# Staging of the adaLN modulation products in a small scratch block during the attention loop, with one copy into `mod` per trip

A Trainium2 kernel in raw Bass, reviewed for correctness before it was run.

## The reference

~~~python
import jax, jax.numpy as jnp
from jax import lax
import numpy as np
D_MODEL = 1024
BATCH = 1
SEQ = 256
DEPTH = 1
DEC_BATCH = 1
DEC_SEQ = 1024
PAST_LEN = 256
GRID_W = 64
HEAD_DIM = 64
D_A = 512
H_A = D_A // HEAD_DIM
D_B = 512
H_B = D_B // HEAD_DIM
R_DECAY = 64
R_ICLR = 64
R_GATE = 128
WIN_ROWS = 8
WIN_COLS = 16
D_FF = 2816
N_MOD = 6
D_IN = 3 * D_A + R_DECAY + R_ICLR + R_GATE + 3 * D_B + 2 * D_MODEL
EPS = 1e-6
GN_EPS = 64e-5
DECAY_SCALE = 0.606531
NEG_INF = -1e30
Q_BLOCK = 128
ATTN_SCALE = HEAD_DIM ** -0.5
kernel_name = "hybrid_rwkv7_natten_prefix_denoise_step"
def rmsnorm(x, g):
    xf = x.astype(jnp.float32)
    y = xf * lax.rsqrt(jnp.mean(xf * xf, axis=-1, keepdims=True) + EPS)
    return (y * g.astype(jnp.float32)).astype(x.dtype)
def modulation(cond, w_ada, b_ada):
    m = jax.nn.silu(cond) @ w_ada + b_ada
    return jnp.split(m[..., None, :], N_MOD, axis=-1)
def dwconv3(x, w):
    xp = jnp.pad(x, ((0, 0), (1, 1), (0, 0)))
    return xp[:, :-2] * w[0] + xp[:, 1:-1] * w[1] + xp[:, 2:] * w[2]
def heads(x, n_heads):
    b, t, _ = x.shape
    return x.reshape(b, t, n_heads, HEAD_DIM).transpose(0, 2, 1, 3)
def merge_heads(x):
    b, h, t, d = x.shape
    return x.transpose(0, 2, 1, 3).reshape(b, t, h * d)
def to_scan(t):
    t = jnp.stack([t[:, :, 0], jnp.flip(t[:, :, 1], axis=1)], axis=2)
    b, n = t.shape[:2]
    return t.reshape(b, n, 2, H_A, HEAD_DIM).transpose(1, 0, 2, 3, 4)
def from_scan(y):
    y = y.transpose(1, 0, 2, 3, 4)
    return y[:, :, 0] + jnp.flip(y[:, :, 1], axis=1)
def rwkv_scan(s0, r, w, a, b, k, v):
    def step(s, inp):
        r_t, w_t, a_t, b_t, k_t, v_t = inp
        sa = jnp.einsum('bdhvk,bdhk->bdhv', s, a_t)
        s = s * w_t[..., None, :] + sa[..., None] * b_t[..., None, :] + v_t[..., None] * k_t[..., None, :]
        return s, jnp.einsum('bdhvk,bdhk->bdhv', s, r_t)
    s_fin, y = lax.scan(step, s0, (r, w, a, b, k, v))
    return y, s_fin
def rwkv_branch(r, k, v, xw, xa, xg, s0, lp):
    out_dtype = r.dtype
    r, k, v, xw, xa, xg = [t.astype(jnp.float32) for t in (r, k, v, xw, xa, xg)]
    b, n, _ = r.shape
    decay = jnp.exp(-DECAY_SCALE * jax.nn.sigmoid(
        lp['decay_w0'] + jnp.einsum('btr,drc->btdc', jnp.tanh(xw), lp['decay_up'])))
    iclr = jax.nn.sigmoid(lp['iclr_a0'] + jnp.einsum('btr,drc->btdc', xa, lp['iclr_up']))
    kk = (k * lp['k_k']).reshape(b, n, H_A, HEAD_DIM)
    kk = kk / jnp.maximum(jnp.linalg.norm(kk, axis=-1, keepdims=True), 1e-12)
    kk = kk.reshape(b, n, D_A)
    k_dir = k[:, :, None] * (1.0 + (iclr - 1.0) * lp['k_a'])
    both = lambda t: jnp.broadcast_to(t[:, :, None], (b, n, 2, D_A))
    y, s_fin = rwkv_scan(s0, to_scan(both(r)), to_scan(decay), to_scan(both(-kk)),
                         to_scan(both(kk) * iclr), to_scan(k_dir), to_scan(both(v)))
    y = from_scan(y)
    mu = jnp.mean(y, axis=-1, keepdims=True)
    var = jnp.mean(jnp.square(y - mu), axis=-1, keepdims=True)
    y = ((y - mu) * lax.rsqrt(var + GN_EPS)).reshape(b, n, D_A) * lp['gn_w'] + lp['gn_b']
    rh, kh, vh = (t.reshape(b, n, H_A, HEAD_DIM) for t in (r, k, v))
    bonus = (jnp.sum(rh * kh * lp['r_k'], axis=-1, keepdims=True) * vh).reshape(b, n, D_A)
    g = jax.nn.sigmoid(xg) @ lp['gate_up']
    return ((y + bonus) * g).astype(out_dtype), s_fin
def context_attention(q, k, v):
    b, h, n, d = q.shape
    qb = q.reshape(b, h, n // Q_BLOCK, Q_BLOCK, d).transpose(2, 0, 1, 3, 4)
    def block(qi):
        s = jnp.einsum('bhqd,bhkd->bhqk', qi, k).astype(jnp.float32) * ATTN_SCALE
        p = jax.nn.softmax(s, axis=-1).astype(v.dtype)
        return jnp.einsum('bhqk,bhkd->bhqd', p, v)
    o = lax.map(block, qb)
    return o.transpose(1, 2, 0, 3, 4).reshape(b, h, n, d)
def neighbourhood_attention(q, k, v, k_ctx, v_ctx, rel_bias):
    b, h, n, d = q.shape
    rows = n // GRID_W
    kh = min(WIN_ROWS, rows)
    qg = q.reshape(b, h, rows, GRID_W, d)
    kg = k.reshape(b, h, rows, GRID_W, d)
    vg = v.reshape(b, h, rows, GRID_W, d)
    col = jnp.arange(GRID_W)
    col_start = jnp.clip(col - WIN_COLS // 2, 0, GRID_W - WIN_COLS)
    col_ok = (col[None, :] >= col_start[:, None]) & (col[None, :] < col_start[:, None] + WIN_COLS)
    dc = jnp.clip(col[None, :] - col[:, None], -(WIN_COLS - 1), WIN_COLS - 1) + (WIN_COLS - 1)
    row_off = jnp.arange(kh)
    def row_block(r):
        r0 = jnp.clip(r - kh // 2, 0, rows - kh)
        qr = lax.dynamic_index_in_dim(qg, r, axis=2, keepdims=False)
        kr = lax.dynamic_slice_in_dim(kg, r0, kh, axis=2)
        vr = lax.dynamic_slice_in_dim(vg, r0, kh, axis=2)
        dr = r0 + row_off - r + (WIN_ROWS - 1)
        bias = rel_bias[:, dr[:, None, None], dc[None]]
        s_win = jnp.einsum('bhqd,bhrkd->bhqrk', qr, kr).astype(jnp.float32) * ATTN_SCALE
        s_win = s_win + bias.transpose(0, 2, 1, 3).astype(jnp.float32)[None]
        s_win = jnp.where(col_ok[:, None, :], s_win, NEG_INF).reshape(b, h, GRID_W, kh * GRID_W)
        s_ctx = jnp.einsum('bhqd,bhld->bhql', qr, k_ctx).astype(jnp.float32) * ATTN_SCALE
        p = jax.nn.softmax(jnp.concatenate([s_win, s_ctx], axis=-1), axis=-1).astype(v.dtype)
        o = jnp.einsum('bhqn,bhnd->bhqd', p[..., :kh * GRID_W], vr.reshape(b, h, kh * GRID_W, d))
        return o + jnp.einsum('bhql,bhld->bhqd', p[..., kh * GRID_W:], v_ctx)
    o = lax.map(row_block, jnp.arange(rows))
    return o.transpose(1, 2, 0, 3, 4).reshape(b, h, n, d)
def conv_ffn(h, lp):
    u, gte = jnp.split(h @ lp['w_ffn_up'], 2, axis=-1)
    u = dwconv3(u, lp['conv_ffn'])
    return (jax.nn.gelu(u) * gte) @ lp['w_ffn_down']
def layer(x, cond, lp, ctx=None):
    sh1, sc1, g1, sh2, sc2, g2 = modulation(cond, lp['w_ada'], lp['b_ada'])
    h = rmsnorm(x, lp['norm1_g']) * (1 + sc1) + sh1
    z = h @ lp['w_in']
    r, k, v = jnp.split(dwconv3(z[..., :3 * D_A], lp['conv_rkv']), 3, axis=-1)
    splits = np.cumsum([R_DECAY, R_ICLR, R_GATE, D_B, D_B, D_B, D_MODEL]).tolist()
    xw, xa, xg, qb, kb, vb, ga, gb = jnp.split(z[..., 3 * D_A:], splits, axis=-1)
    qb, kb, vb = heads(qb, H_B), heads(kb, H_B), heads(vb, H_B)
    if ctx is None:
        s0 = jnp.zeros((x.shape[0], 2, H_A, HEAD_DIM, HEAD_DIM), jnp.float32)
        y_b = context_attention(qb, kb, vb)
    else:
        k_ctx, v_ctx, s0 = ctx
        y_b = neighbourhood_attention(qb, kb, vb, k_ctx, v_ctx, lp['rel_bias'])
    y_a, s_fin = rwkv_branch(r, k, v, xw, xa, xg, s0.astype(jnp.float32), lp)
    mixed = jax.nn.sigmoid(ga) * (y_a @ lp['w_out_a']) + jax.nn.sigmoid(gb) * (merge_heads(y_b) @ lp['w_out_b'])
    x = x + g1 * (mixed @ lp['w_out'])
    h2 = rmsnorm(x, lp['norm2_g']) * (1 + sc2) + sh2
    x = x + g2 * conv_ffn(h2, lp)
    if ctx is None:
        return x, kb, vb, s_fin
    return x
def setup_inputs(seed: int = 0) -> dict:
    key = jax.random.key(seed)
    ks = jax.random.split(key, 31)
    nrm = lambda i, shape, scale=1.0: scale * jax.random.normal(ks[i], shape, jnp.float32)
    conv_center = jnp.array([0.0, 1.0, 0.0], jnp.float32)[None, :, None]
    return {
        'x_prompt': nrm(0, (BATCH, SEQ, D_MODEL)),
        'x_sample': nrm(1, (DEC_BATCH, DEC_SEQ, D_MODEL)),
        'c': nrm(2, (DEC_BATCH, D_MODEL)),
        'cache_k': nrm(3, (DEC_BATCH, DEPTH, H_B, PAST_LEN, HEAD_DIM)),
        'cache_v': nrm(4, (DEC_BATCH, DEPTH, H_B, PAST_LEN, HEAD_DIM)),
        'state_rwkv': nrm(5, (DEC_BATCH, DEPTH, 2, H_A, HEAD_DIM, HEAD_DIM), 0.5),
        'c_ctx': nrm(6, (D_MODEL,)),
        'norm1_g': 1.0 + nrm(7, (DEPTH, D_MODEL), 0.02),
        'norm2_g': 1.0 + nrm(8, (DEPTH, D_MODEL), 0.02),
        'w_ada': nrm(9, (DEPTH, D_MODEL, N_MOD * D_MODEL), 0.5 * D_MODEL ** -0.5),
        'b_ada': nrm(10, (DEPTH, N_MOD * D_MODEL), 0.01),
        'w_in': nrm(11, (DEPTH, D_MODEL, D_IN), D_MODEL ** -0.5),
        'conv_rkv': conv_center + nrm(12, (DEPTH, 3, 3 * D_A), 0.3),
        'decay_w0': nrm(13, (DEPTH, 2, D_A), 0.5),
        'decay_up': nrm(14, (DEPTH, 2, R_DECAY, D_A), 0.5 * R_DECAY ** -0.5),
        'iclr_a0': nrm(15, (DEPTH, 2, D_A), 0.5),
        'iclr_up': nrm(16, (DEPTH, 2, R_ICLR, D_A), 0.5 * R_ICLR ** -0.5),
        'gate_up': nrm(17, (DEPTH, R_GATE, D_A), R_GATE ** -0.5),
        'k_k': 0.85 + nrm(18, (DEPTH, D_A), 0.1),
        'k_a': 1.0 + nrm(19, (DEPTH, D_A), 0.1),
        'r_k': nrm(20, (DEPTH, H_A, HEAD_DIM), 0.5),
        'gn_w': 1.0 + nrm(21, (DEPTH, D_A), 0.02),
        'gn_b': nrm(22, (DEPTH, D_A), 0.01),
        'rel_bias': nrm(23, (DEPTH, H_B, 2 * WIN_ROWS - 1, 2 * WIN_COLS - 1), 0.5),
        'w_out_a': nrm(24, (DEPTH, D_A, D_MODEL), D_A ** -0.5),
        'w_out_b': nrm(25, (DEPTH, D_B, D_MODEL), D_B ** -0.5),
        'w_out': nrm(26, (DEPTH, D_MODEL, D_MODEL), D_MODEL ** -0.5),
        'w_ffn_up': nrm(27, (DEPTH, D_MODEL, 2 * D_FF), D_MODEL ** -0.5),
        'conv_ffn': conv_center + nrm(28, (DEPTH, 3, D_FF), 0.3),
        'w_ffn_down': nrm(29, (DEPTH, D_FF, D_MODEL), D_FF ** -0.5),
        'norm_f_g': 1.0 + nrm(30, (D_MODEL,), 0.02),
    }
def reference(x_prompt, x_sample, c, cache_k, cache_v, state_rwkv, c_ctx,
              norm1_g, norm2_g, w_ada, b_ada, w_in, conv_rkv, decay_w0, decay_up,
              iclr_a0, iclr_up, gate_up, k_k, k_a, r_k, gn_w, gn_b, rel_bias,
              w_out_a, w_out_b, w_out, w_ffn_up, conv_ffn, w_ffn_down, norm_f_g):
    params = {
        'norm1_g': norm1_g, 'norm2_g': norm2_g, 'w_ada': w_ada, 'b_ada': b_ada,
        'w_in': w_in, 'conv_rkv': conv_rkv, 'decay_w0': decay_w0, 'decay_up': decay_up,
        'iclr_a0': iclr_a0, 'iclr_up': iclr_up, 'gate_up': gate_up, 'k_k': k_k,
        'k_a': k_a, 'r_k': r_k, 'gn_w': gn_w, 'gn_b': gn_b, 'rel_bias': rel_bias,
        'w_out_a': w_out_a, 'w_out_b': w_out_b, 'w_out': w_out, 'w_ffn_up': w_ffn_up,
        'conv_ffn': conv_ffn, 'w_ffn_down': w_ffn_down,
    }
    xp, xs = x_prompt, x_sample
    new_k, new_v, new_s = [], [], []
    for l in range(DEPTH):
        lp = {name: arr[l] for name, arr in params.items()}
        xp, k_l, v_l, s_l = layer(xp, c_ctx, lp)
        new_k.append(k_l)
        new_v.append(v_l)
        new_s.append(s_l)
        xs = layer(xs, c, lp, (cache_k[:, l], cache_v[:, l], state_rwkv[:, l]))
    y_prompt = rmsnorm(xp, norm_f_g)
    y_sample = rmsnorm(xs, norm_f_g)
    new_cache_k = jnp.stack(new_k, axis=1)
    new_cache_v = jnp.stack(new_v, axis=1)
    new_state_rwkv = jnp.stack(new_s, axis=1)
    return (y_prompt, y_sample, new_cache_k, new_cache_v, new_state_rwkv)
_drawn_inputs = setup_inputs
def setup_inputs(seed=0):
    import zlib
    import numpy as np
    out = dict(_drawn_inputs(seed))
    spreads = {}
    factors = {'cache_k': 52.024,
     'cache_v': 43.92,
     'state_rwkv': 8.0,
     'norm2_g': 8.0,
     'k_k': 11.069,
     'gn_w': 33.308,
     'gn_b': 63.964,
     'rel_bias': 58.749,
     'norm_f_g': 2.749}
    for name, (base, spread) in spreads.items():
        noise = np.random.default_rng([zlib.crc32(name.encode()), seed]).standard_normal(out[name].shape)
        drawn = base * np.exp(spread * noise) if base else spread * noise
        out[name] = __import__('jax').numpy.asarray(drawn.astype(out[name].dtype))
    for name, factor in factors.items():
        out[name] = (out[name] * factor).astype(out[name].dtype)
    return out
~~~

## The kernel before

This version passed the check below.

Parts that the change does not touch are left out, as marked.

~~~python
import concourse.bass as bass
from concourse import mybir
from concourse.alu_op_type import AluOpType as ALU
from contextlib import ExitStack, contextmanager
import numpy as np
F32 = mybir.dt.float32
F32R = mybir.dt.float32r
ACT = mybir.ActivationFunctionType
AX = mybir.AxisListType
P = 128
D = 1024
KB = D // P
CTX, LAT = 256, 1024
T = CTX + LAT
TB = T // P
HD = 64
NP = 4
DFF = 2816
FB = DFF // P
GRID = 64
ROWS = LAT // GRID
WIN_R, WIN_C = 8, 16
NDR = 2 * WIN_R - 1
NDC = 2 * WIN_C - 1
EPS, GN_EPS = 1e-6, 64e-5
KAPPA = 0.606531
SCALE = HD ** -0.5
NEG = -1e30
C = 64
NC_CTX, NC = CTX // C, T // C
LEVELS = [1, 2, 4, 8, 16, 32]
SEGS = [(0, 256), (256, 512), (768, 512)]
B_Q, B_K, B_V, B_GA, B_GB = 14, 18, 22, 26, 34
PARAMS = {}
# ... lines 35 to 37 left out
N_PARAMS = sum(n for _, n in PARAMS.values())
CONSTS = {}
# ... lines 40 to 42 left out
N_CONSTS = sum(n for _, n in CONSTS.values())
# ... lines 44 to 76 left out
class Steps:
# ... lines 78 to 82 left out
    def settle(self):
        self.eng.wait_ge(self.sem, self.base + self.n)
    def link(self, ins):
        self.step(ins)
        self.settle()
    @contextmanager
    def loop(self, first, last, per):
        before = self.n
        with self.eng.Fori(first, last) as i:
            self.base, self.n = (i - first) * per + before, 0
            yield i
# ... lines 94 to 97 left out
def build(nc, dram):
    ctx = ExitStack()
    with ctx:
        def sem(name):
            return ctx.enter_context(nc.semaphore(name))
        WORDS = 53200
        MEMORY_AT = -(-nc.sbuf_base // 32) * 32
        placed = []
        PS = ctx.enter_context(nc.psum_tensor("PS", [P, 8, 512], F32))
# ... lines 107 to 125 left out
        prm = keep(N_PARAMS)
        mod = keep(48, 2)
        gsc1 = keep(KB, 2)
        gsc2 = keep(KB, 2)
        tokstat = keep(2, TB)
        eps_c = keep(2)
        FREE = keep.at
# ... lines 133 to 151 left out
        RING = WORDS - 6 * KB * P
# ... lines 153 to 157 left out
        s1 = Space(FREE)
        hH = s1(KB, T, dtype=F32R)
        ybT = s1(NP, T)
        AFTER_YB = s1.at
        LO_AT = AFTER_YB + 12 * T
        h_full = view(LO_AT, KB, T)
        hL = view(LO_AT, KB, T, dtype=F32R)
        UPPER = LO_AT + KB * T
        x10 = s1(TB, D)
        diag = s1(TB, P)
        sq = s1(2, D)
        assert s1.at <= LO_AT
        s2 = Space(AFTER_YB)
        qkv_lo = view(s2.at, 3, KB, P, dtype=F32R)
        qkv_ring = s2(3, KB, P)
        NU = 4 + ROWS
        qbd = s2(NU, P)
        kT = s2(T)
        vtok = s2(TB, P)
        vodd = s2(TB - 3, P)
        kctok = s2(2, P)
        kcT = s2(CTX)
        vctok = s2(2, P)
        bias_flipped = s2(NDR, 64)
        bias = s2(NDR, 64)
        scr = s2(3, 768)
        pT = s2(6, P)
        newk = s2(2, P)
        rowstat = s2(3, 3)
        assert s2.at <= LO_AT
        s2 = Space(UPPER)
        pT = [pT, view(s2.at, 6, P)]
        val_T = s2(T)
        qkv_hi = s2(3, KB, P, dtype=F32R)
        assert s2.at <= WORDS - 4 * D
        ada_first = view(LO_AT, 4, 2 * D)
        cond_raw = view(LO_AT + 8 * D, 2, D)
        ada_ring = view(WORDS - 4 * D, 2, D)
        silu = view(WORDS - 2 * D, 2, D)
        ada_products = [view(UPPER, D), view(s2.at - 3 * KB * P, D)]
        cond_sig = view(UPPER + D, 2, D)
        consts_in = sem("consts_in")
        x_in = [sem(f"x_in{b}") for b in range(TB)]
        ada_in = [sem(f"ada_in{s}") for s in range(4)]
        ada_used = sem("ada_used")
        sumsq_done = sem("sumsq_done")
        diag_ready = sem("diag_ready")
        cond_ready = sem("cond_ready")
        mod_done = sem("mod_done")
        gsc_ready = sem("gsc_ready")
        h_done = sem("h_done")
        h_rounded, h_split = sem("h_rounded"), sem("h_split")
        qkv_split = sem("qkv_split")
        h_out_a, h_out_d = sem("h_out_a"), sem("h_out_d")
        act_steps, dve_steps, pool_steps = (sem(n) for n in ("act_steps", "dve_steps", "pool_steps"))
        qkv_in = [sem(f"qkv_in{s}") for s in range(3)]
        cache_in = [sem(f"cache_in{s}") for s in range(3)]
        proj_done = sem("proj_done")
        proj_out_a, proj_out_d = sem("proj_out_a"), sem("proj_out_d")
        vodd_in = sem("vodd_in")
        newkv_out = sem("newkv_out")
        scored = sem("scored")
        win_out, ctx_out = sem("win_out"), sem("ctx_out")
        max_ready, exp_done, recip_ready, p_ready = (sem(n) for n in ("max_ready", "exp_done", "recip_ready", "p_ready"))
        pt_done = sem("pt_done")
        pt_out_a, pt_out_d = sem("pt_out_a"), sem("pt_out_d")
        o_done, o_out = sem("o_done"), sem("o_out")
        zeroed = sem("zeroed")
        PROJ = 16
        PROJ_A, PROJ_D = 10, 6
        def unit_window(u):
            r = u - 4
            r0 = min(max(r - WIN_R // 2, 0), ROWS - WIN_R)
            return r0, (r0 - r + WIN_R - 1) * 64
        def unit_keys(u):
            if u < 4:
                return [(vtok, 0), (vtok, 1)]
            r0, _ = unit_window(u)
            src = [(vtok, 2 + r0 // 2 + b) for b in range(4)] if r0 % 2 == 0 else \
                  [(vodd, (r0 - 1) // 2 + b) for b in range(4)]
            return src + [(vctok, 0), (vctok, 1)]
        ADA_FIRST, ADA_PAIR = 16, 8
        ADA_AT = 3
# ... lines 241 to 244 left out
        KK_AT = LO_AT
# ... lines 246 to 248 left out
        SXG_AT = s3.at
# ... lines 250 to 253 left out
        ZP = T + 3
# ... lines 255 to 262 left out
        AR = wk(2, NP, 192)
        GB = wk(2, NP, 192)
        GK = wk(2, NP, 192)
# ... lines 266 to 268 left out
        Q = wk(2, NP, P)
        S = wk(2, NP, P)
        BD_B, BD_K, BD_V = wk(NP, P), wk(NP, P), wk(NP, P)
        Tm, Z = wk(NP, P), wk(NP, P)
        RH, U = wk(NP, P), wk(NP, P)
        E = wk(2, NP, C)
        PX = wk(3, NP, C)
        SG = wk(2, NP, C)
        TMP = wk(NP, C)
        assert wk.at <= AFTER_YB, wk.at
        wk = Space(SXG_AT)
        RESET = wk(NP * C)
        PEND = wk(2, NP)
        BK = wk(NP, C)
        CS = wk(NP, C)
# ... lines 284 to 286 left out
        SI = wk(2, NP, P)
# ... lines 288 to 290 left out
        NUNIT = 2 * NC
# ... lines 292 to 294 left out
        RKV_TILES = 14
# ... lines 296 to 311 left out
        SCAN_ZEROED = 5
        OPS_PAIR = 25
# ... lines 314 to 324 left out
        mixL = view(FREE + 2 * KB * T, KB, T, dtype=F32R)
        assert FREE + 3 * KB * T == LO_AT
        gates = view(UPPER, 2, T)
        mixH = view(FREE, KB, T, dtype=F32R)
# ... lines 329 to 351 left out
        GATE_TILE = RKV_TILES
        WO_TILE = GATE_TILE + 2 * KB
        FFN_TILE = WO_TILE + KB
        FFN_USED = FFN_TILE
        W4 = RKV_TILES // 2
        WO = W4 + 2 * KB
        WF = WO + KB // 2
        NG = FB // 2
# ... lines 360 to 381 left out
        def _(sp):
# ... lines 383 to 385 left out
            def load_first(q):
                if q >= 4:
                    sp.wait_ge(ada_used, 2 * q - 6)
                sp.dma_start(ada_first[:, q % 4, :].rearrange("p (a k) -> p a k", k=D),
                             dram["w_ada"][2 * q:2 * q + 2].rearrange("a p k -> p a k")).then_inc(ada_in[q % 4], 16)
# ... lines 391 to 398 left out
            def load_ada(n, s):
                sp.wait_ge(ada_used, n - 1)
                sp.dma_start(ada_ring[:, s, :], dram["w_ada"][bass.ds(n, 1)].rearrange("a p n -> p (a n)")).then_inc(ada_in[s], 16)
            sp.wait_ge(h_done, 3 * KB)
            sp.dma_start(dram["start"], ident[0:1, 0:64]).then_inc(newkv_out, 16)
            def attention(i, first=False):
                for s, col in enumerate((B_Q, B_K, B_V)):
                    sp.wait_ge(proj_done, i * PROJ + 1)
                    sp.dma_start(qkv_ring[:, s].rearrange("p k n -> p (k n)"),
                                 dram["w_in"][bass.ds(i + col, 1)].rearrange("a p n -> p (a n)")).then_inc(qkv_in[s], 16)
                sp.wait_ge(o_done, i * NU + 1)
                sp.dma_start(kctok, dram["ck"][bass.ds(i, 1)].rearrange("a b s c -> s (a b) c")).then_inc(cache_in[0], 16)
                sp.dma_start(vctok, dram["cv"][bass.ds(i, 1)].rearrange("a b s c -> s (a b) c")).then_inc(cache_in[1], 16)
                for hh in range(2):
                    rb = dram["rel"]
                    win = rb[bass.ds(i * (2 * NDR * NDC) + hh * NDR * NDC, 1)]
                    src = bass.AP(win.tensor, win.offset, [[1, 64], [NDC, NDR], [1, 64]])
                    sp.dma_start(one_head(bias_flipped, hh), src).then_inc(cache_in[2], 16)
                for s in range(2):
                    load_ada(i * ADA_PAIR + (ADA_FIRST + s), s)
# ... lines 419 to 422 left out
                sp.wait_ge(proj_out_d, i * PROJ_D + PROJ_D)
                sp.dma_start(dram["new_k"][bass.ds(i, 1)].rearrange("a b s c -> s (a b) c"), newk[:, :, :]).then_inc(newkv_out, 16)
                sp.dma_start(dram["new_v"][bass.ds(i, 1)].rearrange("a b s c -> s (a b) c"), vtok[:, 0:2, :]).then_inc(newkv_out, 16)
                if first:
                    sp.wait_ge(h_split, KB)
# ... lines 428 to 433 left out
            with sp.Fori(1, NP) as i:
                attention(i)
            def load_tile(s, src, split=None):
                if split is not None:
                    sp.wait_ge(w_split, split)
                sp.dma_start(raw[s].rearrange("p k n -> p (k n)"), src).then_inc(w_in[s], 16)
            def w_in_block(idx):
                return dram["w_in"][bass.ds(idx, 1)].rearrange("a p n -> p (a n)")
# ... lines 442 to 469 left out
            def load_mix(n, first):
                for q, (gate, out) in enumerate(((B_GA, "w_oa"), (B_GB, "w_ob"))):
# ... lines 472 to 474 left out
                    sp.dma_start(raw[1][:, 0:NP, :].rearrange("p k n -> p (k n)"),
                                 dram[out][bass.ds(n, 1)].rearrange("a p n -> p (a n)")).then_inc(w_in[1], 16)
            load_mix(0, True)
            with sp.Fori(1, KB) as n:
# ... lines 479 to 512 left out
        def _(pe):
# ... lines 514 to 732 left out
            def seq_u(n, d):
# ... lines 734 to 736 left out
                four(6, lambda j: Q[:, d, j, :], lambda j: RH[:, j, :]).then_inc(u_done, 1)
            def seq_y(n, d, half):
                pe.wait_ge(u_out, n + 1)
                if not (isinstance(n, int) and n == 0):
# ... lines 741 to 746 left out
                if half == 1:
                    ins.then_inc(y_done, 1)
            def seq_state(n, d, half):
                for j in (2 * half, 2 * half + 1):
                    out = PS[:, 6, j * P:(j + 1) * P]
# ... lines 752 to 968 left out
        def _(act):
            A = Steps(act, act_steps)
# ... lines 971 to 985 left out
            for k in range(KB):
                act.wait_ge(h_done, 3 * k + 2)
                act.activation(h_full[:, k, 256:768], PS[:, 3 * (k % 2) + 1, :], ACT.Identity,
                               bias=mod[:, k, 1:2], scale=gsc1[:, k, 1:2]).then_inc(h_out_a, 1)
                if k >= 1:
                    round_h(k - 1)
            round_h(KB - 1)
            def attention(i):
                for g, (t0, n) in enumerate(SEGS):
# ... lines 995 to 997 left out
                    A.step(act.activation(dst[0:64, :, 0:64], src[0:64], ACT.Copy))
                    act.activation(dst[64:128, :, 64:128], src[64:128], ACT.Copy).then_inc(proj_out_a, 1)
                act.wait_ge(proj_done, i * PROJ + 1 + 9)
                act.activation(kcT, PS[:, 1, 0:256], ACT.Copy).then_inc(proj_out_a, 1)
# ... lines 1002 to 1088 left out
            def act_values(n, e, at):
                if not (isinstance(n, int) and n == 0):
                    act.wait_ge(tr_done, n * 3)
                A.step(act.activation(BD_V[0:64, :, 0:64], vT[0:64, :, bass.ds(at, C)], ACT.Copy))
                act.activation(BD_V[64:128, :, 64:128], vT[64:128, :, bass.ds(at, C)], ACT.Copy).then_inc(vt_ready, 1)
            def act_sigmoid(n):
                act.wait_ge(sw_ready, n + 1)
# ... lines 1096 to 1104 left out
            def act_half(n, d, seq, front):
# ... lines 1106 to 1108 left out
                for q, (dst, bank) in enumerate(((Bt, 7), (Kt, 0))):
                    act.wait_ge(tr_done, n * 3 + q + 1)
                    act.activation(flat(dst[:, d, :, :]), PS[:, bank, :], ACT.Copy).then_inc(tr_out, 1)
                act.wait_ge(tr_done, n * 3 + 3)
                act.activation(flat(Vt[:, d, :, :]), PS[:, 7, :], ACT.Copy).then_inc(tr_out, 1)
# ... lines 1114 to 1147 left out
            act_pair(0, True, seq=False)
            with A.loop(1, NC_CTX, 4) as i:
                act_pair(i, True)
            act_keep_state(0)
            act_half(2 * NC_CTX, 0, True, chunk_at(1, NC_CTX, False))
            act_keep_state(1)
            act_half(2 * NC_CTX + 1, 1, True, chunk_at(0, NC_CTX + 1, False))
            with A.loop(NC_CTX + 1, NC - 1, 4) as i:
                act_pair(i, False)
            act_pair(NC - 1, False, last=True)
# ... lines 1158 to 1180 left out
            mix_gates(0)
            with A.loop(1, KB, 4) as n:
                mix_gates(n)
            act.wait_ge(w_used, WO_TILE)
# ... lines 1185 to 1194 left out
            for g, (t0, m) in enumerate(SEGS):
                c = 0 if g == 0 else 1
                for k in range(KB):
                    act.wait_ge(h2_scaled, g * KB + k + 1)
                    act.activation(h2H[:, k, t0:t0 + m], h2_scaled_x[:, k, t0:t0 + m], ACT.Identity,
                                   bias=mod[:, 24 + k, c:c + 1]).then_inc(h2_rounded, 1)
            def ffn_values(i, odd, slot):
                f = i * 2 + odd
# ... lines 1203 to 1205 left out
                    act.wait_ge(uconv_ready, f - 1)
                for g, (t0, m) in enumerate(SEGS):
                    at = t0 + (1 if g == 0 else 2)
                    ins = act.activation(upad[:, odd, at:at + m], PS[:, g, 0:m], ACT.Copy)
                    if g < 2:
                        A.step(ins)
                    else:
                        ins.then_inc(u_copied, 1)
                act.wait_ge(uconv_ready, f + 1)
                act.activation(uconv[odd][:, 0:T], uconv[odd][:, 0:T], ACT.Gelu_apprx_tanh).then_inc(gelu_ready, 1)
                act.wait_ge(fact_ready, f + 1)
                act.activation(factH[:, slot, :], fact[:, slot, :], ACT.Copy).then_inc(fact_rounded, 1)
            act.wait_ge(pad_zeroed, 2)
            ffn_values(0, 0, 1)
            ffn_values(0, 1, 0)
            with A.loop(0, (NG - 1) // 2, 8) as j:
                for i, even_slot in ((j * 2 + 1, 2), (j * 2 + 2, 1)):
                    ffn_values(i, 0, even_slot)
                    ffn_values(i, 1, 0)
            for b in range(TB):
                act.wait_ge(yt_done, b + 1)
                if b == 0:
                    act.wait_ge(down_out, NG * KB)
                else:
                    act.wait_ge(yss_ready, 2 * b)
                banks = PS[:, 2 * (b % 4):2 * (b % 4) + 2, :].rearrange("p a n -> p (a n)")
                act.activation(y_sq, banks, ACT.Square, accum_out=tstat[:, 0, b:b + 1]).then_inc(yss_ready, 1)
                act.wait_ge(yss_ready, 2 * b + 1)
                act.activation(tstat[:, 1, b:b + 1], tstat[:, 0, b:b + 1], ACT.Sqrt, bias=eps_c[:, 0:1], scale=1.0 / D) \
                    .then_inc(yss_ready, 1)
        @block.vector
        def _(dve):
            V = Steps(dve, dve_steps)
            stt, tt, ts = dve.scalar_tensor_tensor, dve.tensor_tensor, dve.tensor_scalar
            dve.memset(eps_c[:, 0:1], EPS).then_inc(zeroed, 1)
            V.step(dve.memset(eps_c[:, 1:2], GN_EPS))
            dve.wait_ge(act_steps, 1)
            tt(silu, cond_sig, cond_raw, ALU.mult).then_inc(cond_ready, 1)
            dve.wait_ge(cond_ready, 1)
            def ada_product(n, c, src, spare):
                return dve.tensor_tensor_reduce(spare, src, silu[:, c, :], 1.0, 0.0, ALU.mult, ALU.add,
                                                mod[:, bass.ds(n, 1), c:c + 1].rearrange("p a c -> p (a c)"))
            for n in range(ADA_FIRST):
                if n == 11:
                    dve.wait_ge(sumsq_done, TB + 1)
                    V.link(dve.reciprocal(tokstat[:, 1, :], tokstat[:, 1, :]))
                    for b in range(TB):
                        ts(diag[:, b, :], ident, tokstat[:, 1, b:b + 1], None, ALU.mult).then_inc(diag_ready, 1)
                q, half = n // 2, ada_first[:, n // 2 % 4, n % 2 * D:(n % 2 + 1) * D]
                if n % 2 == 0:
                    dve.wait_ge(ada_in[q % 4], 16 * (q // 4 + 1))
                V.link(ada_product(n, 0, half, ada_products[0]))
                ada_product(n, 1, half, ada_products[0]).then_inc(ada_used, 1)
                dve.wait_ge(ada_used, n + 1)
            def mod_blocks(a, b):
                tt(mod[:, a:b, :], mod[:, a:b, :], par("b_ada")[:, a:b].unsqueeze(2).to_broadcast([P, b - a, 2]), ALU.add).then_inc(mod_done, 1)
            def scale_with_gain(dst, blk, gain, ev):
                V.link(ts(dst[:, :, :], mod[:, blk:blk + KB, :], 1.0, None, ALU.add))
                tt(dst[:, :, :], dst[:, :, :], par(gain).unsqueeze(2).to_broadcast([P, KB, 2]), ALU.mult) \
                    .then_inc(ev, 1)
            mod_blocks(0, ADA_FIRST)
            dve.wait_ge(mod_done, 1)
            scale_with_gain(gsc1, 8, "norm1", gsc_ready)
            dve.wait_ge(gsc_ready, 1)
            def rest_of_h(k):
                dve.wait_ge(h_rounded, k + 1)
                tt(hL[:, k, :], h_full[:, k, :], hH[:, k, :], ALU.subtract).then_inc(h_split, 1)
            for k in range(KB):
                for g in (0, 2):
                    t0, n = SEGS[g]
                    dve.wait_ge(h_done, 3 * k + g + 1)
                    c = 0 if g == 0 else 1
                    ts(h_full[:, k, t0:t0 + n], PS[:, 3 * (k % 2) + g, 0:n], gsc1[:, k, c:c + 1], mod[:, k, c:c + 1],
                       ALU.mult, ALU.add).then_inc(h_out_d, 1)
                if k >= 1:
                    rest_of_h(k - 1)
            rest_of_h(KB - 1)
            def attention(i):
                for g, (t0, n) in enumerate(SEGS):
                    dve.wait_ge(proj_done, i * PROJ + 1 + 4 + g)
                    dve.tensor_copy(kT[:, t0:t0 + n], PS[:, 3 + g, 0:n]).then_inc(proj_out_d, 1)
                for n, (bank, d0, nd) in enumerate([(6, 0, 8), (0, 8, 7)]):
                    dve.wait_ge(proj_done, i * PROJ + 1 + 7 + n)
                    part = bias[:, d0:d0 + nd, :]
                    V.link(tt(part, PS[:, bank, 0:nd * 64].rearrange("p (d c) -> p d c", c=64),
                              win_ok.unsqueeze(1).to_broadcast([P, nd, 64]), ALU.mult))
                    tt(part, part, win_neg.unsqueeze(1).to_broadcast([P, nd, 64]), ALU.add).then_inc(proj_out_d, 1)
                dve.wait_ge(proj_done, i * PROJ + 1 + 13)
                dve.wait_ge(newkv_out, i * 32 + 16)
                dve.tensor_copy(newk[:, :, :].rearrange("p b n -> p (b n)"), PS[:, 5, 0:256]).then_inc(proj_out_d, 1)
                dve.wait_ge(proj_out_d, i * PROJ_D + PROJ_D)
                for t in range(NU + 3):
                    if 1 <= t <= NU:
                        u = t - 1
                        dve.wait_ge(exp_done, i * NU + u + 1)
                        dve.reciprocal(rowstat[:, u % 3, 2:3], rowstat[:, u % 3, 1:2]).then_inc(recip_ready, 1)
                    if t < NU:
                        u, bank = t, 2 * (t % 2)
                        lo = 512 if u < 4 else 0
                        dve.wait_ge(ctx_out, i * NU + u + 1)
                        if u >= 4:
                            _, b0 = unit_window(u)
                            stt(scr[:, u % 3, 0:512], PS[:, bank, :], SCALE,
                                bias[:, b0 // 64:b0 // 64 + 8, :].rearrange("p d c -> p (d c)"), ALU.mult, ALU.add) \
                                .then_inc(win_out, 1)
                            dve.wait_ge(win_out, i * ROWS + u - 3)
                        if u >= 3:
                            dve.wait_ge(p_ready, i * NU + u - 2)
                        dve.tensor_reduce(rowstat[:, u % 3, 0:1], scr[:, u % 3, lo:768], AX.X, ALU.max, negate=True) \
                            .then_inc(max_ready, 1)
                    if 2 <= t < NU + 2:
                        u = t - 2
                        if u >= 4:
                            dve.wait_ge(pt_done, i * NU + u + 1)
                            dve.wait_ge(o_done, i * NU + u)
                            dve.tensor_copy(pT[u % 2][:, 4:6, :].rearrange("p b n -> p (b n)"), PS[:, 5, 0:256]).then_inc(pt_out_d, 1)
                    if t >= 3:
                        u = t - 3
                        dve.wait_ge(o_done, i * NU + u + 2)
                        for h in range(2):
                            dst = ybT[:, bass.ds(i, 1), u * 64:(u + 1) * 64].rearrange("p a t -> p (a t)")
                            dve.tensor_copy(dst[64 * h:64 * h + 64], PS[64 * h:64 * h + 64, 6, 64 * h:64 * h + 64]) \
                                .then_inc(o_out, 1)
                    if ADA_AT <= t < ADA_AT + 2 * ADA_PAIR:
                        s, c = (t - ADA_AT) // 2, (t - ADA_AT) % 2
                        if c == 0:
                            dve.wait_ge(ada_in[s % 2], i * (ADA_PAIR // 2 * 16) + (32 + (s // 2 + 1) * 16))
                            V.link(ada_product(i * ADA_PAIR + (ADA_FIRST + s), 0, ada_ring[:, s % 2, :], ada_products[1]))
                        else:
                            ada_product(i * ADA_PAIR + (ADA_FIRST + s), 1, ada_ring[:, s % 2, :], ada_products[1]) \
                                .then_inc(ada_used, 1)
                            dve.wait_ge(ada_used, i * ADA_PAIR + (ADA_FIRST + s + 1))
            with V.loop(0, NP, 2 + ADA_PAIR) as i:
                attention(i)
            dve.wait_ge(ada_used, 48)
            mod_blocks(ADA_FIRST, 48)
            dve.wait_ge(mod_done, 2)
            scale_with_gain(gsc2, 32, "norm2", gsc_ready)
            dve.wait_ge(gsc_ready, 2)
            def conv_taps(name, idx, tap):
                at = PARAMS[name][0]
                return prm[:, bass.ds(idx * 3 + (at + tap), 1)]
            def conv(idx, s):
                dve.wait_ge(z_out, idx + 1)
                V.link(ts(convt, zpad[:, s % 2, 1:ZP - 1], conv_taps("conv_rkv", idx, 1), None, ALU.mult))
                V.link(stt(convt, zpad[:, s % 2, 0:ZP - 2], conv_taps("conv_rkv", idx, 0), convt, ALU.mult, ALU.add))
                dst = rkv[:, bass.ds(idx, 1), :].rearrange("p a t -> p (a t)")
                V.step(stt(dst[:, 0:CTX], zpad[:, s % 2, 2:CTX + 2], conv_taps("conv_rkv", idx, 2), convt[:, 0:CTX],
                           ALU.mult, ALU.add))
                stt(dst[:, CTX:T], zpad[:, s % 2, CTX + 3:ZP], conv_taps("conv_rkv", idx, 2), convt[:, CTX + 1:T + 1],
                    ALU.mult, ALU.add).then_inc(conv_done, 1)
                dve.wait_ge(conv_done, idx + 1)
            for s in range(4):
                conv(s, s)
            with V.loop(1, 3, 12) as i:
                for s in range(4):
                    conv(i * 4 + s, s)
            dve.wait_ge(w_used, RKV_TILES)
            dve.wait_ge(h_kept, 32)
            for j in range(NP):
                ts(kk[:, j, :], kTr[:, j, :], par("k_k", j), None, ALU.mult).then_inc(kkraw_ready, 1)
            dve.wait_ge(norm_ready, 1)
            V.link(ts(inv_tok, inv_tok, 1e-12, None, ALU.max))
            dve.reciprocal(inv_tok, inv_tok).then_inc(inv_ready, 1)
            dve.wait_ge(kkraw_ready, NP)
            for j in range(NP):
                for g, (t0, n) in enumerate(SEGS):
                    dve.wait_ge(kkinv_done, 3 * j + g + 1)
                    tt(kk[:, j, t0:t0 + n], kk[:, j, t0:t0 + n], PS[:, 3 * (j % 2) + g, 0:n], ALU.mult).then_inc(kk_ready, 1)
            dve.wait_ge(kk_ready, 3 * NP)
            for d in range(2):
                dve.memset(S[:, d, :, :], 0.0).then_inc(s_ready, 1)
            dve.wait_ge(scan_zeroed, SCAN_ZEROED)
            dve.wait_ge(state_in, 80)
            def codes_bias(n, e):
                dve.wait_ge(code_done, n + 1)
                at = PARAMS["bias_wi"][0] + 8 * e
                tt(SG[:, :, :, :].rearrange("p q j t -> p (q j) t"), PS[:, 0, :].rearrange("p (q t) -> p q t", t=C),
                   prm[:, at:at + 8].unsqueeze(2).to_broadcast([P, 8, C]), ALU.add).then_inc(sw_ready, 1)
            def decay_sums(n, e, at):
                dve.wait_ge(sig_done, n + 1)
                sg, cs, e0, e1 = SG[:, 0, :, :], CS[:, :, :], E[:, 0, :, :], E[:, 1, :, :]
                out = e1 if e == 0 else cs
                V.link(dve.tensor_tensor_scan(out.rearrange("p j t -> p (j t)"), RESET, sg.rearrange("p j t -> p (j t)"),
                                              0.0, ALU.mult, ALU.add))
                if e == 0:
                    tt(e0, e1, sg, ALU.subtract).then_inc(e_ready, 1)
                else:
                    V.link(tt(e0, cs[:, :, C - 1:C].to_broadcast([P, NP, C]), cs, ALU.subtract))
                    tt(e1, e0, sg, ALU.add).then_inc(e_ready, 1)
                V.link(stt(TMP, SG[:, 1, :, :], -1.0, par("k_a").unsqueeze(2).to_broadcast([P, NP, C]), ALU.add, ALU.mult))
                V.link(stt(TMP, TMP, 1.0, kTr[:, :, bass.ds(at, C)], ALU.add, ALU.mult))
            def key_operands(n, e):
                dve.wait_ge(exps_done, n + 1)
# ... lines 1400 to 1406 left out
            def operands(n, e, at):
                for h in range(2):
                    r, c = slice(64 * h, 64 * h + 64), slice(64 * h, 64 * h + 64)
                    V.step(stt(AR[r, e, :, c], kk[r, :, bass.ds(at, C)], -1.0, PX[r, 0, :, :], ALU.mult, ALU.mult))
                V.step(tt(AR[:, e, :, P:192], rT[:, :, bass.ds(at, C)], PX[:, 1, :, :], ALU.mult))
                end = C - 1 if e == 0 else 0
                dve.tensor_copy(PEND[:, e, :].unsqueeze(2), PX[:, 1, :, end:end + 1]).then_inc(front_done, 1)
                V.settle()
            def dve_half(n, d, seq, front, y_at):
                e = 1 - d
                for q, dst in enumerate((GB, GK)):
                    for b in range(2):
                        dve.wait_ge(gram_done, n * 4 + 2 * q + b + 1)
                        tt(dst[:, d, 2 * b:2 * b + 2, :], PS[:, 1 + 2 * q + b, 0:384].rearrange("p (j t) -> p j t", t=192),
                           gram_mask[:, d, :].unsqueeze(1).to_broadcast([P, 2, 192]), ALU.mult).then_inc(gram_out, 1)
                    if q == 0:
                        dve.wait_ge(gram_out, n * 4 + 2)
                        V.link(tt(Q[:, d, :, :], GB[:, d, :, 0:P],
                                  level_mask[:, d, 0, :].unsqueeze(1).to_broadcast([P, NP, P]), ALU.mult))
                        tt(Q[:, d, :, :], Q[:, d, :, :], ident.unsqueeze(1).to_broadcast([P, NP, P]), ALU.add) \
                            .then_inc(q2_ready, 1)
                for lv in range(5):
                    dve.wait_ge(lz_done, n * 5 + lv + 1)
                    tt(Z, PS[:, 1, :].rearrange("p (j t) -> p j t", t=P), ident.unsqueeze(1).to_broadcast([P, NP, P]),
                       ALU.add).then_inc(lz_ready, 1)
                    if lv == 3 and seq:
                        dve_seq(n - 1, e, y_at)
# ... lines 1434 to 1441 left out
            def dve_seq(n, d, at):
                dve.wait_ge(y_done, n + 1)
                yc = ya[:, :, bass.ds(at, C)]
                tt(yc, yc, PS[:, 5, 0:NP * C].rearrange("p (j t) -> p j t", t=C), ALU.add).then_inc(y_out, 1)
                dve.wait_ge(st_done, n + 1)
                s = S[:, d, :, :]
                V.link(tt(s, s, PS[:, 6, :].rearrange("p (j v) -> p j v", v=P), ALU.add))
                tt(s, s, PEND[:, d, :].unsqueeze(2).to_broadcast([P, NP, P]), ALU.mult).then_inc(s_ready, 1)
                dve.wait_ge(s_ready, n + 3)
# ... lines 1451 to 1462 left out
            dve_pair(0, True, seq=False)
            with V.loop(1, NC_CTX, OPS_PAIR) as i:
                dve_pair(i, True)
            switch_state(0)
            dve_half(2 * NC_CTX, 0, True, chunk_at(1, NC_CTX, False), chunk_at(1, NC_CTX - 1, True))
            switch_state(1)
            dve_half(2 * NC_CTX + 1, 1, True, chunk_at(0, NC_CTX + 1, False), chunk_at(0, NC_CTX, False))
            with V.loop(NC_CTX + 1, NC - 1, OPS_PAIR) as i:
                dve_pair(i, False)
            dve_pair(NC - 1, False, last=True)
# ... lines 1473 to 1501 left out
            def mix_products(n, meanwhile=()):
# ... lines 1503 to 1515 left out
                dve.wait_ge(mix_out, n * 2 + 2)
                tt(out, out, gates[:, 1, :], ALU.add).then_inc(mix_ready, 1)
                dve.wait_ge(mix_ready, n + 1)
            dve.wait_ge(ya_ready, 3 * NP)
# ... lines 1520 to 1525 left out
            for n in range(KB):
# ... lines 1527 to 1531 left out
                for g, (t0, m) in enumerate(SEGS):
                    dve.wait_ge(x1_out, 3 * n + g + 1)
                    dve.wait_ge(xt_done, 3 * n + g + 1)
                    tt(x1[:, n, t0:t0 + m], x1[:, n, t0:t0 + m], PS[:, 6 + (3 * n + g) % 2, 0:m], ALU.add).then_inc(xt_out, 1)
            dve.wait_ge(ms_ready, 1)
            V.link(dve.reciprocal(tokstat[:, 1, :], tokstat[:, 0, :]))
# ... lines 1538 to 1541 left out
            LAG = 2
            for at in range(len(parts) + LAG):
# ... lines 1544 to 1550 left out
                if at >= LAG:
# ... lines 1552 to 1555 left out
                    stt(h2L[:, k, t0:t0 + m], h2_scaled_x[:, k, t0:t0 + m], mod[:, 24 + k, c:c + 1],
                        h2H[:, k, t0:t0 + m], ALU.add, ALU.subtract).then_inc(h2_ready, 1)
            def ffn_values(i, odd, slot):
                f = i * 2 + odd
# ... lines 1560 to 1568 left out
                stt(u[:, CTX:T], upad[:, odd, CTX + 3:ZP], conv_taps("conv_ffn", f, 2), u[:, CTX + 1:T + 1],
                    ALU.mult, ALU.add).then_inc(uconv_ready, 1)
                dve.wait_ge(gelu_ready, f + 1)
                dve.wait_ge(w_used, used + 2)
# ... lines 1573 to 1615 left out
        def _(pool):
            G = Steps(pool, pool_steps)
# ... lines 1618 to 1620 left out
            with G.loop(0, NP, 3) as i:
                pool.wait_ge(ada_used, i * ADA_PAIR + ADA_FIRST)
                for s in range(3):
                    pool.wait_ge(qkv_in[s], i * 16 + 16)
                    G.link(pool.tensor_tensor(qkv_hi[:, s, :, :], qkv_ring[:, s, :, :], ones_tile, ALU.mult))
                    pool.tensor_tensor(qkv_lo[:, s, :, :], qkv_ring[:, s, :, :], qkv_hi[:, s, :, :],
                                       ALU.subtract).then_inc(qkv_split, 1)
            def split_tile(s, loads, used, src=None):
                src = raw[s] if src is None else src
                pool.wait_ge(w_in[0 if src is raw[0] else 1], loads * 16)
                if used is not None:
                    pool.wait_ge(w_used, used)
                G.link(pool.tensor_tensor(hi[s], src, ones_tile, ALU.mult))
                pool.tensor_tensor(lo[s], src, hi[s], ALU.subtract).then_inc(w_split, 1)
            pool.wait_ge(ada_used, 48)
            for s in range(2):
                split_tile(s, 1, None)
# ... lines 1638 to 1656 left out
            def pool_keys(n, at):
                pool.wait_ge(sig_done, n + 1)
                if not (isinstance(n, int) and n == 0):
                    pool.wait_ge(front_done, n)
                pool.tensor_tensor(BK, kk[:, :, bass.ds(at, C)], SG[:, 1, :, :], ALU.mult).then_inc(bk_ready, 1)
            def pool_half(n, d, front):
                pool.wait_ge(gram_out, n * 4 + 2)
# ... lines 1664 to 1700 left out
            for n in range(KB):
# ... lines 1702 to 1708 left out
                else:
                    pool.wait_ge(x1sq_added, n)
                    pool.tensor_tensor(x1sq_sum, x1sq_sum, x1sq, ALU.add).then_inc(x1sq_added, 1)
            pool.wait_ge(ms_done, 1)
            pool.memset(upad[:, :, :], 0.0).then_inc(pad_zeroed, 1)
# ... lines 1714 to 1747 left out
def kernel(**inputs):
# ... lines 1749 to 1800 left out
    for name, v in ins.items():
        arrays[f"in_{name}"] = np.ascontiguousarray(v)
        dram[name] = nc.dram_tensor(f"in_{name}", v.shape, mybir.dt.from_np(v.dtype), kind="ExternalInput").ap()
    for name, shape in outs.items():
        dram[name] = nc.dram_tensor(f"out_{name}", shape, F32, kind="ExternalOutput").ap()
    dram["start"] = nc.dram_tensor("start", (1, 64), F32).ap()
    dram["h_kept"] = nc.dram_tensor("h_kept", (P, 2 * KB * T), F32).ap()
    dram["sxg_kept"] = nc.dram_tensor("sxg_kept", (P, T), F32).ap()
    dram["yb_kept"] = nc.dram_tensor("yb_kept", (P, NP * T), F32).ap()
# ... lines 1810 to 1817 left out
~~~

## The change

In the attention loop, each modulation product wrote its accumulator to a column of `mod` whose address depends on the loop register. The new version sends the sixteen accumulators of a trip to a fixed 8×2 block, `mod_pair`. One register-addressed `tensor_copy` per trip then moves the block into `mod`. `ada_product` now takes its destination, so the sixteen static blocks before the loop still write `mod` directly, and the step count per trip rises by one.

~~~diff
--- before.py
+++ after.py
@@ -193,8 +193,9 @@
         ada_first = view(LO_AT, 4, 2 * D)
         cond_raw = view(LO_AT + 8 * D, 2, D)
         ada_ring = view(WORDS - 4 * D, 2, D)
         silu = view(WORDS - 2 * D, 2, D)
+        mod_pair = view(LO_AT - 16, 8, 2)
         ada_products = [view(UPPER, D), view(s2.at - 3 * KB * P, D)]
         cond_sig = view(UPPER + D, 2, D)
         consts_in = sem("consts_in")
         x_in = [sem(f"x_in{b}") for b in range(TB)]
@@ -1241,11 +1242,10 @@
             V.step(dve.memset(eps_c[:, 1:2], GN_EPS))
             dve.wait_ge(act_steps, 1)
             tt(silu, cond_sig, cond_raw, ALU.mult).then_inc(cond_ready, 1)
             dve.wait_ge(cond_ready, 1)
-            def ada_product(n, c, src, spare):
-                return dve.tensor_tensor_reduce(spare, src, silu[:, c, :], 1.0, 0.0, ALU.mult, ALU.add,
-                                                mod[:, bass.ds(n, 1), c:c + 1].rearrange("p a c -> p (a c)"))
+            def ada_product(dst, c, src, spare):
+                return dve.tensor_tensor_reduce(spare, src, silu[:, c, :], 1.0, 0.0, ALU.mult, ALU.add, dst[:, c:c + 1])
             for n in range(ADA_FIRST):
                 if n == 11:
                     dve.wait_ge(sumsq_done, TB + 1)
                     V.link(dve.reciprocal(tokstat[:, 1, :], tokstat[:, 1, :]))
@@ -1253,10 +1253,10 @@
                         ts(diag[:, b, :], ident, tokstat[:, 1, b:b + 1], None, ALU.mult).then_inc(diag_ready, 1)
                 q, half = n // 2, ada_first[:, n // 2 % 4, n % 2 * D:(n % 2 + 1) * D]
                 if n % 2 == 0:
                     dve.wait_ge(ada_in[q % 4], 16 * (q // 4 + 1))
-                V.link(ada_product(n, 0, half, ada_products[0]))
-                ada_product(n, 1, half, ada_products[0]).then_inc(ada_used, 1)
+                V.link(ada_product(mod[:, n, :], 0, half, ada_products[0]))
+                ada_product(mod[:, n, :], 1, half, ada_products[0]).then_inc(ada_used, 1)
                 dve.wait_ge(ada_used, n + 1)
             def mod_blocks(a, b):
                 tt(mod[:, a:b, :], mod[:, a:b, :], par("b_ada")[:, a:b].unsqueeze(2).to_broadcast([P, b - a, 2]), ALU.add).then_inc(mod_done, 1)
             def scale_with_gain(dst, blk, gain, ev):
@@ -1329,14 +1329,15 @@
                     if ADA_AT <= t < ADA_AT + 2 * ADA_PAIR:
                         s, c = (t - ADA_AT) // 2, (t - ADA_AT) % 2
                         if c == 0:
                             dve.wait_ge(ada_in[s % 2], i * (ADA_PAIR // 2 * 16) + (32 + (s // 2 + 1) * 16))
-                            V.link(ada_product(i * ADA_PAIR + (ADA_FIRST + s), 0, ada_ring[:, s % 2, :], ada_products[1]))
+                            V.link(ada_product(mod_pair[:, s, :], 0, ada_ring[:, s % 2, :], ada_products[1]))
                         else:
-                            ada_product(i * ADA_PAIR + (ADA_FIRST + s), 1, ada_ring[:, s % 2, :], ada_products[1]) \
+                            ada_product(mod_pair[:, s, :], 1, ada_ring[:, s % 2, :], ada_products[1]) \
                                 .then_inc(ada_used, 1)
                             dve.wait_ge(ada_used, i * ADA_PAIR + (ADA_FIRST + s + 1))
-            with V.loop(0, NP, 2 + ADA_PAIR) as i:
+                V.link(dve.tensor_copy(mod[:, bass.ds(i * ADA_PAIR + ADA_FIRST, ADA_PAIR), :], mod_pair))
+            with V.loop(0, NP, 3 + ADA_PAIR) as i:
                 attention(i)
             dve.wait_ge(ada_used, 48)
             mod_blocks(ADA_FIRST, 48)
             dve.wait_ge(mod_done, 2)
~~~

## The check

The check is the build for the chip, then a run in the instruction-level simulator with its race detector on. The run must end, and the outputs must be finite and agree with the reference within bounds. The ways it can end:

A. it passes
B. a data race: two accesses to the same memory (SBUF, PSUM or DRAM) that nothing orders, a PSUM bank conflict among them
C. a semaphore race: a wait that different increments can meet, or an increment or clear that is not ordered with a wait and can change what the wait sees
D. deadlock or hang: instructions wait on each other for ever, whether the build finds the cycle, the simulator stops, or the run times out
E. NaN or inf turns up in an output or on the way
F. wrong values: finite, but they differ from the reference by more than the check allows
G. a read of memory that was never written or still holds another tile's data, or an access out of bounds
H. the build refuses the kernel: no space, an operand or instruction that the hardware rules do not allow, or a check of the builder such as low-precision accumulation
I. the chip stops the program with an error

## The review, before the run

**Placement of `mod_pair`.** This is the largest risk, because the block is a raw `view(LO_AT - 16, 8, 2)` and not an allocation.

`LO_AT` is `AFTER_YB + 12 * T`, that is `AFTER_YB + 15360`. The lower `s2` space starts at `AFTER_YB` and holds, in words:
- `qkv_ring` 3072, `qbd` 2560, `kT` 1280, `vtok` 1280, `vodd` 896
- `kctok`, `kcT` and `vctok` 768 together
- the two bias tables 1920, `scr` 2304, `pT` 768, `newk` 256, `rowstat` 9

The sum is 15113. `mod_pair` covers words 15344 to 15360, so 231 words lie free below it. `hL` and `h_full` begin at `LO_AT`, exactly where it ends.

In the earlier phase, `x10`, `diag` and `sq` take 10240 + 1280 + 2048 = 13568 words from `AFTER_YB`. Nothing in flight from the norm phase reaches the block either. `ada_first` starts at `LO_AT`.

**Reuse after attention.** The Pool engine leaves `pool.wait_ge(ada_used, 48)` before the last copy has run, so `ada_used` does not protect the copy's read. What matters is who next writes these 16 words.

The 12·T gap matches `rkv`, indexed 0 to 11. Its last slab would end at `LO_AT`, and `KK_AT = LO_AT` fits that reading. `conv` writes `rkv` on the Vector engine, after the copy has been settled by `V.link`. `mixL` also covers the words, but only after the scan. The weight tiles appear to belong at `RING`, near the end of memory. The `s3` declarations are not shown, so this is the place that deserves the least trust.

**Order within a trip.**
- The c = 0 products are settled by `V.link`. The c = 1 products are followed by `dve.wait_ge(ada_used, i * ADA_PAIR + (ADA_FIRST + s + 1))`. At s = 7 that wait has the full count, so all sixteen accumulators have landed before the copy.
- The copy itself is inside `V.link`. The next trip therefore cannot overwrite `mod_pair` while it is being read.
- All writers and readers of the block in this phase are on the Vector engine.

**Coverage.** `t` runs to 22, and the products occupy t = 3 to 18. That gives s = 0 to 7 with c = 0 and 1, so all sixteen words are written every trip and the copy reads nothing unwritten.

**Destination.** `bass.ds(i * ADA_PAIR + ADA_FIRST, ADA_PAIR)` starts at 16, 24, 32 and 40. The four trips fill blocks 16 to 47 once each and stay within the 48. Source and destination are both [128, 8, 2] in fp32.

**Readers of `mod`.** Blocks 16 and above are first read by `mod_blocks(ADA_FIRST, 48)` on the same engine, after the settled copy. Later readers on other engines come behind that stage. ScalarE's earlier bias reads use column blocks 0 to 7, which the copy does not touch.

**Step counts.** One trip holds two bias links, eight product links and one copy link: 11. `V.loop(0, NP, 3 + ADA_PAIR)` says 11. The base for later waits moves by four in total through the same `Steps` object. No raw wait on `dve_steps` is visible. `ada_used` still gains eight per trip, 16 to 48, so SP and Pool waits are unchanged.

**Products buffer.** `ada_products[1]` still overlays `qkv_hi`. It keeps its order through Pool's `pool.wait_ge(ada_used, i * ADA_PAIR + ADA_FIRST)`. Only the accumulator's address moved.

**Shapes and build.** `mod[:, n, :]` and `mod_pair[:, s, :]` are [128, 2], and `dst[:, c:c + 1]` is [128, 1], as before. All operands start at partition 0, and fp32 alignment holds. PSUM use is unchanged.

**Deadlock.** The copy waits on no other engine, so it adds no cycle.

**Numerics.** The same sums are moved by an fp32 copy, so values do not change.

Chances: A 93%, B 3%, C 0.5%, D 0.5%, E 0.3%, F 1%, G 0.7%, H 0.9%, I 0.1%.

Forecast: A

## The result

The version passed the check.

## An earlier try

An earlier version of this change failed with a data race:

~~~text
RaceCondition: Single-core race (core 0)
WRITE(buffer42_91) without proper synchronization with prior op WRITE(buffer8_57) that updates w_in1 to 16, but this WRITE only waited on w_in1 >= 0. The prior op is SDMA packets on HWDGE queue of SP (qSPDynamicHW) engines 0,1,2,3,4,5,6,7,8,9,10,11,12,13,14,15 (#101 on engine 0).
Prior Instruction I-362 :  SP DMACopy out=[dt.float32@buffer8_57_set:[[1024, 128], [1, 1024]]] in=[dt.float32@in_w_in_set+131072:[[1024, 128], [1, 1024]]] queue=qSPDynamicHW mode=Copy oob_is_err=True cce_op=AluOpType.bypass single_packet=False ant_dge_precooked=True  update:S[w_in1]+=16
Current Instruction I-8433 : DVE TENSOR_TENSOR_REDUCE wait:S[ada_in0]>=R[DVE_tmp_8430] out=[dt.float32@buffer44_93_set:[[1024, 128], [1, 1024]], dt.float32@buffer42_91_set+12:[[16, 128], [1, 1]]] in=[dt.float32@buffer40_89_set:[[2048, 128], [1, 1024]], dt.float32@buffer41_90_set:[[2048, 128], [1, 1024]], 0, 1] isa_opcode=174 verify=True op_name=TENSOR_TENSOR_REDUCE rd1_en=True subdim=0 shape=CustomDveShape.TTSS imm2=0.0 row=1 perf_max=0 stateful=False 
~~~

From that version to this one:

~~~diff
--- before.py
+++ after.py
@@ -183,24 +183,24 @@
         scr = s2(3, 768)
         pT = s2(6, P)
         newk = s2(2, P)
         rowstat = s2(3, 3)
         assert s2.at <= LO_AT
         s2 = Space(UPPER)
         pT = [pT, view(s2.at, 6, P)]
         val_T = s2(T)
         qkv_hi = s2(3, KB, P, dtype=F32R)
-        assert s2.at <= WORDS - 4 * D - 16
+        assert s2.at <= WORDS - 4 * D
         ada_first = view(LO_AT, 4, 2 * D)
         cond_raw = view(LO_AT + 8 * D, 2, D)
         ada_ring = view(WORDS - 4 * D, 2, D)
         silu = view(WORDS - 2 * D, 2, D)
-        mod_pair = view(WORDS - 4 * D - 16, 8, 2)
+        mod_pair = view(LO_AT - 16, 8, 2)
         ada_products = [view(UPPER, D), view(s2.at - 3 * KB * P, D)]
         cond_sig = view(UPPER + D, 2, D)
         consts_in = sem("consts_in")
         x_in = [sem(f"x_in{b}") for b in range(TB)]
         ada_in = [sem(f"ada_in{s}") for s in range(4)]
         ada_used = sem("ada_used")
         sumsq_done = sem("sumsq_done")
         diag_ready = sem("diag_ready")
         cond_ready = sem("cond_ready")
~~~

## Why

**Placement decides this change, and an earlier try shows it.** Between that try and this version only two lines differ. One is `mod_pair = view(LO_AT - 16, 8, 2)`, where the earlier version had `view(WORDS - 4 * D - 16, 8, 2)`. The other is the assert that went with the old place. The waits, the copy and the step counts were the same in both, so the move is what removed the reported race.

**The earlier place.** `WORDS` is 53200, so the block stood at words 49088 to 49104, just below `ada_ring`. `RING = WORDS - 6 * KB * P` is 47056. Counted in tiles of 1024 words from there, the second tile is 48080 to 49104, and the block is its last 16 words.

The message agrees with this. The prior write is an SP load of 1024 words per partition that raises `w_in1`, from block 1 of `w_in` (offset 131072 is 128 × 1024). It has the form of the load in `load_tile` with s = 1. The current write is a product at element 12 of the block with `ada_in0`, which is s = 6, c = 0. The Vector engine had not waited on `w_in1`; in the printed code it is Pool, in `split_tile`, that waits on `w_in` and reads the tile.

The assert `s2.at <= WORDS - 4 * D - 16` bounded the upper attention space only. It said nothing about weight tiles loaded ahead into the same words.

**The new place.** The lower attention space ends at `AFTER_YB` + 15113 by the declared sizes. The block begins at `AFTER_YB` + 15344 and ends at `LO_AT`, where `hL` begins. The norm phase's `x10`, `diag` and `sq` end at `AFTER_YB` + 13568. A block eight words higher would have lain half inside `hL`, which `rest_of_h` fills just before the attention loop (not run).

Later, `mixL` covers these words: it starts at `FREE + 2 * KB * T`, and the assert puts its end at `LO_AT`. It belongs to the mixing stage, long after the copy. The lines that place `rkv` are left out, so that neighbour rests on the passing run.

**Products before the copy.** The c = 0 products are inside `V.link`. Each c = 1 product is followed by `dve.wait_ge(ada_used, i * ADA_PAIR + (ADA_FIRST + s + 1))`. At s = 7 that is i·8 + 24, the full count for the trip. Indices t = 3 to 18 cover all sixteen words, so the copy reads nothing unwritten.

**The copy before its reader.** `dve.wait_ge(ada_used, 48)` does not cover the copy, since the copy does not raise `ada_used`. The `V.link` around it is what orders the last copy before `mod_blocks(ADA_FIRST, 48)`. Without that link the final read of blocks 40 to 47 would have had no wait behind it (not run). The Trainium skill's page "VectorE: DVE Perf Modes" reports that on silicon a Vector instruction can read stale data from the one before it when no semaphore stands between.

**Step counts.** Each trip makes two bias links, eight product links and one copy link: 11, as `V.loop(0, NP, 3 + ADA_PAIR)` states. Had it stayed at 10, the base in trip i would have been i too low, and linked waits could have been met by earlier increments, unless the left-out end of `loop` refuses a wrong count (not run).

**Destination and values.** The `bass.ds` starts are 16, 24, 32 and 40, eight blocks each, so blocks 16 to 47 are filled once. The copy is fp32 to fp32 and changes no value.

The evidence does not show whether the change saves time, and the message does not name the trip in which the earlier race occurred.

## On a chip

The pass says nothing about speed. The Trainium skill's page "SBUF — State Buffer" says a Vector copy within SBUF can enter a 2-port mode and then excludes GpSimd from the shared ports, so the new copy may briefly hold up Pool's weight splitting; that would cost time, not correctness, and no timing is shown.

## The review in hindsight

The review was right, and it ranked the right danger first: it called placement the largest risk "because the block is a raw `view(LO_AT - 16, 8, 2)` and not an allocation". The deciding step was adding up the lower attention space to 15113 words, which leaves 231 free below the block, and noting that `hL` begins exactly at its end. The earlier try failed on just this kind of question, at another address.

The wait at s = 7, the count of 11 and the remark that `ada_used` does not protect the copy all stand.

One step was softer than it needed to be. "The weight tiles appear to belong at `RING`, near the end of memory" gives no number. `RING` is 47056 and the memory ends at 53200, and by the declared sizes the block lies at least `KB * T` = 10240 words below `UPPER`, which itself lies below the `ada_ring` region. With the tiles at `RING`, as the message of the earlier try suggests, working that out would have closed the doubt about the tiles that the earlier try had run into.

## What to carry to other kernels

When a small scratch block is placed by hand at a free-looking address, list every view that covers those words in the phases that overlap in time, loads issued ahead for the next phase included. An assert that bounds one space does not keep out a prefetch that belongs to another. When a step is added to a loop with a fixed count per trip, recount the steps, and check that the old completion semaphore covers the new instruction; here it did not, and the added link did.
